# A change to a kernel

A Trainium2 kernel in raw Bass. Each change is traced through the code before it is run; then its result is given, and at the end why.

## The inputs

From the reference program:

~~~python
D_MODEL = 1024
BATCH = 1
SEQ = 256
DEPTH = 2
CHUNK = 64
Q_BLOCK = 128
MEM_LEN = 256
A_HEADS = 8
A_HEAD_DIM = 64
A_LEFT_CHUNKS = 8
A_BAND = (A_LEFT_CHUNKS + 1) * CHUNK
A_REL_MIN = -(CHUNK - 1)
A_REL_MAX = 256
A_REL_SIZE = A_REL_MAX - A_REL_MIN + 1
B_HEADS = 8
B_Q_LORA = 384
B_KV_LORA = 256
B_NOPE = 64
B_ROPE = 32
B_V = 64
ROPE_BASE = 10000.0
C_HEADS = 8
C_HEAD_DIM = 64
N_BRANCHES = 3
BRANCH_WIDTH = 512
A_COLS = 3 * A_HEADS * A_HEAD_DIM
B_COLS = B_Q_LORA + B_KV_LORA + B_ROPE
C_COLS = 3 * C_HEADS * C_HEAD_DIM
GATE_COLS = N_BRANCHES * D_MODEL
IN_COLS = A_COLS + B_COLS + C_COLS + C_HEADS + GATE_COLS
XA_HEADS = 4
XA_HEAD_DIM = 128
FFN_HIDDEN = ((8 * D_MODEL // 3 + 255) // 256) * 256
LN_EPS = 1e-5
RMS_EPS = 1e-6
CTX_LEN = 256
GRID_W = 64
A_WIDTH = 512
A_GROUPS = 4
CHUNK_2 = 128
B_QK_DIM = 64
B_V_DIM = 2 * B_QK_DIM
B_WIDTH = B_HEADS * B_V_DIM
QK_COLS = 2 * B_HEADS * B_QK_DIM
ROPE_THETA = 10000.0
C_WIDTH = 512
CONV_W = 3
N_BRANCH = 3
A_U = 0
def setup_inputs(seed=0):
    out = dict(first_inputs(seed))
    for name, value in second_inputs(seed + 1).items():
        if name != "x":
            out[name + "_2"] = value
    return out
def setup_inputs(seed=0):
    import zlib
    import numpy as np
    out = dict(_drawn_inputs(seed))
    spreads = {}
    factors = {'b_gate': 8.0,
     'b_q_norm': 8.0,
     'b_kv_norm': 8.0,
     'norm1_g_2': 4.497,
     'norm2_g_2': 18.791,
     'sgu_ln_g_2': 49.944,
     'sgu_b_2': 49.648,
     'q_norm_g_2': 29.551,
     'k_norm_g_2': 34.774,
     'lam_q1_2': 3.299,
     'lam_k1_2': 200.0,
     'lam_q2_2': 6.346,
     'lam_k2_2': 200.0,
     'subln_g_2': 200.0,
     'ffn_conv_b_2': 20.447}
    for name, (base, spread) in spreads.items():
        noise = np.random.default_rng([zlib.crc32(name.encode()), seed]).standard_normal(out[name].shape)
        drawn = base * np.exp(spread * noise) if base else spread * noise
        out[name] = __import__('jax').numpy.asarray(drawn.astype(out[name].dtype))
    for name, factor in factors.items():
        out[name] = (out[name] * factor).astype(out[name].dtype)
    return out
~~~

## The kernel

This version passes the check below. Parts that the changes do not touch are left out, as marked.

~~~python
from collections import Counter
from contextlib import ExitStack
import numpy as np
import concourse.bass as bass
from concourse import mybir
F32, F32R, I32, BF16 = mybir.dt.float32, mybir.dt.float32r, mybir.dt.int32, mybir.dt.bfloat16
ALU, ACT, AX = mybir.AluOpType, mybir.ActivationFunctionType, mybir.AxisListType
P, D, T, L = 128, 1024, 256, 2
KD = D // P
CH = 512
SLOTS, RAWS, UNIT = 4, 7, 1024
FFN = 2816
NCH = FFN // 256
LN_EPS, RMS_EPS = 1e-5, 1e-6
ALPHA = (2 * L) ** 0.25
# ... lines 16 to 43 left out
Q2, K2, VL, VC, YB, MG, GB, S2 = 0, 8, 24, 32, 40, 48, 56, 64
# ... lines 45 to 59 left out
        for k0 in (0, KD // 2):
# ... lines 61 to 70 left out
    for half in range(2):
# ... lines 72 to 74 left out
def stream(v):
# ... lines 76 to 95 left out
    def chunk(w, c, kn=KD, k=0, kper=2, width=CH):
        for j in range(k, k + kn, kper):
            unit(w, [(i, c) for i in range(j, j + kper)], width)
    def wide(w, kn, k=0):
# ... lines 100 to 103 left out
        for half in range(2):
            unit(w, [(kn - 2, half * CH), (kn - 1, half * CH)], CH)
    paired = {n: v[n].reshape(L, D, 2, NCH, 256).swapaxes(2, 3).reshape(L, D, 2 * FFN) for n in ("ffn_w_gu", "ffn_up_2")}
    for l in range(L):
# ... lines 108 to 135 left out
        first = len(units)
# ... lines 137 to 202 left out
    def next(self, sem, n=1, view=""):
        self.seen[(sem.name, view)] += n
        return self.seen[(sem.name, view)]
    def ahead(self, sem, n=1, view=""):
        return self.seen[(sem.name, view)] + n
    def skip(self, sem, n=1, view=""):
# ... lines 209 to 215 left out
def build(nc, a, split, n_first):
# ... lines 217 to 219 left out
    with ExitStack() as ctx:
# ... lines 221 to 223 left out
        in_both = ctx.enter_context(nc.sbuf_tensor("in_both", [P, 2, KD * T], F32R))
        in_hi, in_lo = in_both[:, 0, :], in_both[:, 1, :]
        Z = sb("Z", 72 * T)
        br_hi, br_lo = sb("br_hi", 16 * T, F32R), sb("br_lo", 16 * T, F32R)
# ... lines 228 to 244 left out
        lin = ctx.enter_context(nc.psum_tensor("lin", [P, 2, 2 * CH], F32))
        aux = ctx.enter_context(nc.psum_tensor("aux", [P, 4, CH], F32))
        def sem(name):
            return ctx.enter_context(nc.semaphore(name))
        hi_ready = sem("hi_ready")
        lo_pool = sem("lo_pool")
        units_used = sem("units_used")
        x_ready = sem("x_ready")
        x_hi = sem("x_hi")
        first_hi = sem("first_hi")
        inputs_ready = sem("inputs_ready")
        resid_ready = sem("resid_ready")
# ... lines 257 to 266 left out
        tiles_done = sem("tiles_done")
# ... lines 268 to 327 left out
        kv_landed = sem("kv_landed")
        lam_sum = sem("lam_sum")
        lam_exp = sem("lam_exp")
        sgu_landed = sem("sgu_landed")
# ... lines 332 to 337 stand in the diff
        out_sent = sem("out_sent")
        x_landed = [sem(f"x_landed{i}") for i in range(2)]
        ctx_landed = sem("ctx_landed")
        const_landed = sem("const_landed")
# ... lines 342 to 349 left out
        lin_free = [sem(f"lin_free{i}") for i in range(2)]
        def zt(i, n=1):
            return Z[:, i * T:(i + n) * T]
# ... lines 353 to 356 left out
        def half(h):
            return slice(h * 4 * T, (h + 1) * 4 * T)
# ... lines 359 to 414 left out
        def quarter(q):
            return slice(q * CH, (q + 1) * CH)
# ... lines 417 to 426 left out
        def _(sp):
            t = Count()
            sp.dma_start(x[:, half(0)], a["x_t"][:, half(0)]).then_inc(x_landed[0], 16)
            between = {0: ((x[:, half(1)], a["x_t"][:, half(1)], x_landed[1]), (silc[:, :], a["c_pair"], c_landed)),
# ... lines 431 to 443 left out
            for q in range(4):
                sp.wait_ge(out_ready, t.next(out_ready, 2))
                sp.dma_start(a["out"][:, quarter(q)], x[:, quarter(q)]).then_inc(out_sent, 16)
# ... lines 447 to 455 left out
        def _(pe):
            t = Count()
            n = [0, 0]
            ident, ones = c1[:, 0:128], c1[:, 128:256]
# ... lines 460 to 481 left out
            def feature_units(p, kn=KD, kper=2, base=0, src=None, width=CH, tiles=((0, P), (P, P), (2 * P, P), (3 * P, P)), fresh=(),
                              after=()):
                xh, xl = src or (in_hi, in_lo)
                pe.wait_ge(lin_free[p], t.next(lin_free[p]))
                for k0 in range(0, kn, kper):
                    wh, wl, low = next_unit()
                    runs = [(k,) for k in range(k0, k0 + kper)] if len(fresh) == KD else [range(k0, k0 + kper)]
                    for i, ks in enumerate(runs):
                        if len(fresh) == KD and ks == (0,):
                            pe.wait_ge(first_hi, t.next(first_hi))
                            for j, (c, w) in enumerate(tiles):
                                pe.matmul(lin[0:w, p, j * T:(j + 1) * T], wh[:, c:c + w], tile(xh, base), start=(j % 2 == 0), stop=False,
                                          skip_group_check=True)
                            low_part(low)
                            for j, (c, w) in enumerate(tiles):
                                low_product(lin[0:w, p, j * T:(j + 1) * T], wl[:, c:c + w], tile(xh, base), False)
                            pe.wait_ge(inputs_ready, t.next(inputs_ready))
                            for j, (c, w) in enumerate(tiles):
                                low_product(lin[0:w, p, j * T:(j + 1) * T], wh[:, c:c + w], tile(xl, base), False)
                            continue
                        for k in ks:
                            if k in fresh:
                                pe.wait_ge(inputs_ready, t.next(inputs_ready))
                            for j, (c, w) in enumerate(tiles):
                                c += (k - k0) * width
                                high_product(lin[0:w, p, j * T:(j + 1) * T], wh[:, c:c + w], tile(xh, base + k), tile(xl, base + k),
                                             k == 0 and j % 2 == 0)
                        if i == 0:
                            low_part(low)
                        for k in ks:
                            for j, (c, w) in enumerate(tiles):
                                c += (k - k0) * width
                                mm = low_product(lin[0:w, p, j * T:(j + 1) * T], wl[:, c:c + w], tile(xh, base + k), k == kn - 1)
                    mm.then_inc(units_used, 1)
                    if k0 // kper in after:
                        after[k0 // kper]()
                    yield
            def feature_chunk(*args, **kw):
                run(feature_units(*args, **kw))
            def token_product(out, xh, xl, wh, wl, start, stop):
                token_high(out, xh, xl, wh, start)
                return token_low(out, xh, wl, stop)
            def token_high(out, xh, xl, wh, start):
                pe.matmul(out, xh, wh, start=start, stop=False, skip_group_check=True)
# ... lines 526 to 535 stand in the diff
                        if len(fresh) == KD and ks == (0,):
                            pe.wait_ge(first_hi, t.next(first_hi))
                            halves = [(lin[:, p, tt * CH:(tt + 1) * CH], slice(tt * P, (tt + 1) * P)) for tt in range(2)]
                            for out, s in halves:
                                pe.matmul(out, xh[:, s], wh[:, 0:CH], start=True, stop=False, skip_group_check=True)
                            low_part(low)
                            for out, s in halves:
                                token_low(out, xh[:, s], wl[:, 0:CH], False)
                            pe.wait_ge(inputs_ready, t.next(inputs_ready))
                            for out, s in halves:
                                token_low(out, xl[:, s], wh[:, 0:CH], False)
                            continue
                        for k in ks:
                            if k in fresh:
# ... lines 550 to 564 stand in the diff
                    yield
            def token_chunk(*args, **kw):
                run(token_units(*args, **kw))
            def wide_unit(out, k, kn, src):
                xh, xl = src
                wh, wl, low = next_unit()
                for j in range(KD):
                    high_product(out(j), wh[:, j * P:(j + 1) * P], tile(xh, k), tile(xl, k), k == 0 and j % 2 == 0)
                low_part(low)
                for j in range(KD):
                    mm = low_product(out(j), wl[:, j * P:(j + 1) * P], tile(xh, k), k == kn - 1)
# ... lines 576 to 578 left out
            def last_blocks(out, k, h, src, between=None):
                xh, xl = src
                wh, wl, low = next_unit()
                low_part(low)
                for c in range(4):
# ... lines 584 to 599 stand in the diff
                for q in range(2):
                    pe.wait_ge(resid_ready, t.next(resid_ready))
                    for k in (2 * q, 2 * q + 1):
                        mm = pe.matmul(shares[32 * k:32 * k + 32, :], ones[:, 0:32], x[:, k * T:(k + 1) * T], start=True, stop=True)
                mm.then_inc(shares_done, 1)
            def late_means():
                for q in range(2, 4):
                    pe.wait_ge(resid_ready, t.next(resid_ready))
# ... lines 608 to 613 left out
            def group_squares(tiles, first, last, squared=sq_ready):
                for q in range(first, last):
                    pe.wait_ge(squared, t.next(squared))
                    for k in (2 * q, 2 * q + 1):
                        rows = slice(32 * (k % 4), 32 * (k % 4) + 32)
# ... lines 619 to 633 left out
            def gate_up(p, after=()):
                pe.wait_ge(lin_free[p], t.next(lin_free[p]))
                for k0 in (0, KD // 2):
                    wh, wl, low = next_unit()
# ... lines 638 to 648 left out
            def ffn(after=(), context_norm=False, between=None):
                def down(c):
                    if c != 1:
                        pe.wait_ge(hid_lo, t.next(hid_lo))
                    wh, wl, low = next_unit()
# ... lines 654 to 685 left out
            def modulation_units(p=1):
                pe.wait_ge(lin_free[p], t.next(lin_free[p]))
# ... lines 688 to 719 left out
            def transposes(g):
                first, second = prob(g)
# ... lines 722 to 753 left out
            def forget_queries():
                pe.wait_ge(f_sum, t.next(f_sum))
                pe.wait_ge(lin_free[0], t.next(lin_free[0]))
# ... lines 757 to 760 left out
            def forget_keys(part):
                pe.wait_ge(lin_free[0], t.next(lin_free[0]))
# ... lines 763 to 766 left out
            def first_fill():
# ... lines 768 to 776 left out
                for u in range(3):
                    wh, wl, low = next_unit()
                    low_part(low)
                    for s in range(2):
                        p, k = divmod(2 * u + s, 3)
                        if k == 0:
                            pe.wait_ge(lin_free[p], t.next(lin_free[p]))
# ... lines 784 to 789 left out
                pe.wait_ge(lin_free[0], t.next(lin_free[0]))
                pe.wait_ge(q_rope, t.next(q_rope))
                wh, wl, low = next_unit()
# ... lines 793 to 800 left out
                pe.wait_ge(lin_free[1], t.next(lin_free[1]))
                pe.wait_ge(q_rope, t.next(q_rope))
                wh, wl, low = next_unit()
# ... lines 804 to 842 left out
            def first_layer(l, fill):
# ... lines 844 to 898 left out
                pe.wait_ge(lin_free[1], t.next(lin_free[1]))
# ... lines 900 to 946 left out
            def rms():
# ... lines 948 to 962 left out
                pe.wait_ge(lin_free[0], t.ahead(lin_free[0]))
# ... lines 964 to 966 left out
            def qk_transposes(c, free=None):
                pe.wait_ge(qk_turned, t.next(qk_turned))
                if free:
                    pe.wait_ge(free, t.ahead(free))
# ... lines 971 to 992 left out
            def diff_transposes(n, kts):
                pe.wait_ge(probs_ready, t.next(probs_ready))
                for kt in range(kts):
                    c = n % 2 * CH + kt * P
                    mm = pe.transpose(aux[:, 2, kt * P:(kt + 1) * P], probs[:, c:c + P], ident)
# ... lines 998 to 1009 left out
                if tt == 1:
                    t.skip(yb_taken)
            def second_fill():
                for p in (0, 1, 0):
# ... lines 1014 to 1023 stand in the diff
                    for tt in range(2):
                        c = h % 2 * T + tt * P
# ... lines 1026 to 1031 stand in the diff
                    if stored:
                        pe.wait_ge(kv_landed, t.next(kv_landed, 32))
                    diff_scores(0, kts)
                start()
                token_chunk(1)
                token_chunk(0, after={2: spatial_mix})
                for c in range(4):
                    token_chunk((c + 1) % 2, after={2: lambda: qk_transposes(c, ya_ready if c == 1 else None)})
                token_chunk(1, after={1: first_scores})
                fill = second_fill()
                for n in range(STEPS):
                    advance(fill, DIFF_BEFORE_T[n])
                    diff_transposes(n, kts)
                    if n + 1 < STEPS:
# ... lines 1046 to 1057 stand in the diff
            pe.wait_ge(setup_done, t.next(setup_done))
            fill = None
            for l in range(L):
                fill = first_layer(l, fill)
            def normed_chunk():
                rms()
                feature_chunk(0, fresh=TILES)
            def latent_sums():
                pe.wait_ge(qk_done, t.ahead(qk_done, 0))
                group_squares(MG, 0, 4)
            second_layer(2, False, lambda: None)
            rms()
            token_chunk(0, fresh=TILES)
            token_chunk(1, after={2: lambda: qk_transposes(2)})
            token_chunk(0, after={2: lambda: qk_transposes(3), 3: latent_sums})
            token_chunk(1, after={0: lambda: token_var(0), 1: lambda: spread_inverse(0)})
            for l in range(L):
                second_layer(4, True, normed_chunk if l else lambda: feature_chunk(0, fresh=TILES), l == 1)
        @block.scalar
        def _(act):
            t = Count()
            n = [0]
            def hi_part():
                i = n[0]
                n[0] += 1
                if i < n_units and split[i]:
# ... lines 1084 to 1086 left out
                    act.activation(whi[s % SLOTS][:, :], raw[i % RAWS][:, :], ACT.Copy).then_inc(hi_ready, 1)
            def hi_parts(count):
                for _ in range(count):
                    hi_part()
# ... lines 1091 to 1096 left out
            def evacuate(p, count, dst, src=None, func=ACT.Copy, scale=1.0, more=0):
                hi_parts(count)
                units_done(more)
                act.activation(dst, lin[:, p, :] if src is None else src, func, scale=scale).then_inc(lin_free[p], 1)
            def input_hi(dst, src):
                act.wait_ge(x_ready, t.next(x_ready))
                act.activation(dst, src, ACT.Copy).then_inc(x_hi, 1)
# ... lines 1104 to 1110 left out
            def squares(first, last):
                for q in range(first, last):
                    act.wait_ge(centred, t.next(centred))
                    act.activation(zt(LNSQ + 2 * q, 2), x[:, quarter(q)], ACT.Square).then_inc(sq_ready, 1)
            def normal_hi(name, l, k):
                b = l * NP1 + P1[name + "_b"] + k
                act.wait_ge(x_ready, t.next(x_ready))
                act.activation(in_hi[:, k * T:(k + 1) * T], normal_tile(k), ACT.Identity, bias=par1_all[:, b:b + 1]).then_inc(x_hi if k else first_hi, 1)
# ... lines 1119 to 1121 left out
            def latent_square(q):
                act.activation(zt(MG + 2 * q, 2), x[:, quarter(q)], ACT.Square).then_inc(sq_ready, 1)
# ... lines 1124 to 1128 left out
            def transposed(n, e=0):
                act.wait_ge(trans_done, t.next(trans_done))
                act.activation(probs_tr(e)[:, 0:n], aux[:, 2 + e, 0:n], ACT.Copy).then_inc(pt_ready, 1)
            def output_hi(tile, count, b=3):
                act.wait_ge(pv_done, t.next(pv_done, count))
                act.activation(br_hi[:, tile * T:(tile + 1) * T], aux[:, b, 0:T], ACT.Copy).then_inc(y_hi, 1)
            def gate_units(p, br, d):
# ... lines 1136 to 1141 left out
                i.then_inc(lin_free[p], 1)
                act.drain().then_inc(gate_ready, 1)
                yield
            def first_fill():
                yield from units(3)
# ... lines 1147 to 1149 left out
                yield from units(3)
                evacuate(1, 1, zt(LAT, 4))
                yield
                yield from units(1)
                hi_part()
                units_done()
                act.activation(zt(LAT + 4, 2), lin[:, 0, 0:2 * T], ACT.Copy)
# ... lines 1157 to 1163 left out
                act.preload_act_table(ACT.Exp)
                yield
                hi_part()
                input_hi(br_hi[:, LATB * T:(LATB + 5) * T], zt(LAT, 5))
                yield
                yield from units(1)
                evacuate(1, 1, zt(CQ, 4), scale=64 ** -0.5)
                yield
                hi_part()
                act.wait_ge(f_abs, t.next(f_abs))
                e = zt(TMP + 1)[0:NH]
# ... lines 1175 to 1180 stand in the diff
                act.activation(zt(BQ, 4)[0:64], lin[0:64, 0, :], ACT.Copy, scale=96 ** -0.5).then_inc(lin_free[0], 1)
                yield
                hi_part()
                units_done()
                act.activation(zt(BQ + 4, 4)[0:64], lin[0:64, 1, :], ACT.Copy, scale=96 ** -0.5).then_inc(lin_free[1], 1)
                act.wait_ge(kr_done, t.next(kr_done))
                act.activation(three(zt(BK, 8), 8)[64:128], over(zt(TMP + 3)[64:128], 8, 64), ACT.Copy)
# ... lines 1188 to 1194 left out
                act.activation(out[0:64, 0:8:2], keys[0:64], ACT.Copy)
                act.activation(out[0:64, 1:8:2], keys[64:128], ACT.Copy).then_inc(lin_free[1], 1)
                act.drain().then_inc(b_qk, 1)
                yield
                yield from units(3)
# ... lines 1200 to 1202 left out
                yield from units(3)
# ... lines 1204 to 1207 left out
                for i, (kind, n, d) in enumerate(LATE):
                    if kind == "gate":
                        yield from gate_units((i + 1) % 2, n, d)
                    else:
                        yield from units(2)
            def first_layer(l):
# ... lines 1214 to 1242 left out
                act.activation(br_hi[:, 0:8 * T], zt(MEM, 8), ACT.Copy).then_inc(x_hi, 1)
# ... lines 1244 to 1266 left out
                for q in range(4):
                    if last:
                        act.activation(zt(MG + 2 * q, 2), context[:, quarter(q)], ACT.Square).then_inc(ctx_sq, 1)
# ... lines 1270 to 1280 left out
            def memory_heads():
# ... lines 1282 to 1298 left out
                act.activation(ytok[:, 2 * P:3 * P], lin[:, 0, 0:P], ACT.Copy).then_inc(mod_row, 1)
# ... lines 1300 to 1302 left out
            def norm_with_modulation(l, name, split=True):
# ... lines 1304 to 1321 left out
                act.activation(ytok[:, 2 * P:3 * P], lin[:, 1, 0:P], ACT.Copy).then_inc(mod_row, 1)
            def ffn(conv, context_norm=False):
                def first_tiles(units):
# ... lines 1325 to 1331 left out
                    base = GB if conv else 0
                    act.activation(zt(base + 8, 2), src, ACT.Silu).then_inc(glu_ready, 1)
                    act.wait_ge(hid_f32, t.next(hid_f32))
                    act.activation(br_hi[:, 0:2 * T], zt(base + 12, 2), ACT.Copy).then_inc(hid_hi, 1)
                def hidden(c, units, behind=0):
# ... lines 1337 to 1346 left out
                    act.activation(hidden_tile(br_hi, c), gated_tile(p), ACT.Copy).then_inc(hid_hi, 1)
# ... lines 1348 to 1362 left out
            def modulated_hi(l, shift, k):
                act.wait_ge(x_ready, t.next(x_ready))
                act.activation(in_hi[:, k * T:(k + 1) * T], scaled_tile(k), ACT.Identity, bias=mod[l][:, shift + k:shift + k + 1]).then_inc(x_hi if k else first_hi, 1)
            def rms(l, x, shift, then=None):
                for tiles in PARTS:
                    act.wait_ge(resid2, t.next(resid2, len(tiles)))
                    s = slice(tiles[0] * T, (tiles[-1] + 1) * T)
                    act.activation(zt(MG + tiles[0], len(tiles)), x[:, s], ACT.Square).then_inc(sq_ready, 1)
# ... lines 1371 to 1391 left out
            def qk_out(c, rotate, side=None):
                act.wait_ge(qk_trans, t.next(qk_trans))
                dst = three(zt(Q2 + 4 * c, 4), 4) if c < 2 else key_tiles(c - 2, (0 if rotate else 1) if side is None else side)
                act.activation(dst, three(wide_aux(1 - c % 2), 4), ACT.Copy,
                               scale=1.0 if rotate else qk_gain[:, c // 2:c // 2 + 1]).then_inc(qk_done, 1)
            def diff_exps(n, kts):
                act.wait_ge(maxed, t.next(maxed))
                for m in range(2):
                    s = aux[:, m, 0:kts * P]
                    act.activation(s, s, ACT.Exp, bias=stat(n, "minus")[:, m:m + 1], accum_out=stat(n, "total")[:, m:m + 1])
                act.drain().then_inc(exp_done, 1)
            def gates_out(p, dst):
                units_done()
                act.activation(dst, lin[:, p, :], ACT.Sigmoid).then_inc(lin_free[p], 1)
                act.drain().then_inc(gate_ready, 1)
            def second_fill():
                yield from units(3)
# ... lines 1409 to 1411 left out
                yield from units(4)
                yield from units(4)
                for i in range(4):
                    hi_part()
                    if i == 0:
                        input_hi(br_hi[:, 12 * T:16 * T], lin[:, 0, :])
                    yield
                    yield from units(2)
                    hi_part()
# ... lines 1421 to 1426 stand in the diff
                act.dma_start(zt(S2, 2), a["sgu_w"][l * P:(l + 1) * P, :]).then_inc(sgu_landed, 16)
                act.dma_start(zt(S2 + 2, 2), a["sgu_b"][l:l + 1, :].to_broadcast([P, CH])).then_inc(sgu_landed, 16)
                act.dma_start(zt(S2 + 4, 2), a["lam"][l:l + 1, :].to_broadcast([P, CH])).then_inc(sgu_landed, 16)
                if rotate and l == 1:
# ... lines 1431 to 1434 left out
                hi_parts(4)
# ... lines 1436 to 1441 left out
                qk_chunk(0, value_std, None, lambda: input_hi(br_hi[:, 0:4 * T], wide_aux(0)))
# ... lines 1443 to 1449 left out
                hi_parts(2)
# ... lines 1451 to 1453 left out
                act.activation(small[:, 18:20], small[:, 16:18], ACT.Exp).then_inc(lam_exp, 1)
                hi_parts(3)
# ... lines 1456 to 1468 left out
                hi_parts(1)
                act.wait_ge(yb_sum, t.next(yb_sum))
                act.activation(head_root, small[:, 160:176], ACT.Sqrt, scale=2.0 ** -16).then_inc(yb_std, 1)
                hi_parts(3)
                gates_out(1, zt(GB, 4))
                for h in range(2):
                    act.wait_ge(yb_trans, t.next(yb_trans))
                    act.activation(br_hi[:, (4 + 4 * h) * T:(8 + 4 * h) * T], wide_aux(h), ACT.Copy,
# ... lines 1477 to 1488 stand in the diff
            for p in range(2):
                act.sem_inc(lin_free[p], 1)
            act.dma_start(ytok[:, 0:T].bitcast(I32), a["positions"].to_broadcast([P, T])).then_inc(pos_landed, 16)
            input_hi(in_hi[:, half(0)], x[:, half(0)])
            hi_part()
            input_hi(in_hi[:, half(1)], x[:, half(1)])
            hi_parts(SLOTS - 1)
# ... lines 1496 to 1499 left out
            act.activation(silc_wide[:, :].rearrange("p (k s) -> p k s", s=WIDE)[:, :, 2 * (TURN - 1):2 * TURN],
                           silc[:, :].rearrange("p (k s) -> p k s", s=2), ACT.Copy).then_inc(silu_ready, 1)
# ... lines 1502 to 1504 left out
            act.preload_act_table(ACT.Gelu_apprx_tanh)
# ... lines 1506 to 1537 left out
        def _(dve):
# ... lines 1539 to 1543 left out
            def tt_(dst, a0, b0, op):
                return dve.tensor_tensor(dst, a0, b0, op)
# ... lines 1546 to 1564 left out
            def input_lo(dst, src, hi):
                dve.wait_ge(x_hi, t.next(x_hi))
                tt_(dst, src, hi.bitcast(F32), ALU.subtract).then_inc(inputs_ready, 1)
            def half_lo(h, src):
                input_lo(in_lo[:, half(h)], src[:, half(h)], in_hi[:, half(h)])
            def split_halves(src, scale=None, shift=None):
                for h in range(2):
                    if scale:
                        scale(h)
                        settle()
                    if h == 1:
                        half_lo(0, src)
                    if shift:
# ... lines 1578 to 1596 stand in the diff
                for q in range(4):
                    tt_(three(x[:, quarter(q)], 2), three(x[:, quarter(q)], 2), over(mean_out, 2), ALU.subtract).then_inc(centred, 1)
            def inverse_std():
                dve.wait_ge(std_ready, t.next(std_ready))
                dve.reciprocal(token_inverse, token_std).then_inc(inverse_ready, 1)
            def quarter_lo(q, src):
                input_lo(in_lo[:, quarter(q)], src, in_hi[:, quarter(q)])
            def scale_tiles(name, l):
                dve.wait_ge(inverse_wide, t.next(inverse_wide))
                for k in range(KD + 1):
                    if k < KD:
                        if k > 2:
                            settle()
                        dve.scalar_tensor_tensor(normal_tile(k), x[:, k * T:(k + 1) * T], par1(name + "_g", l, k), inverse_out(1),
                                                 ALU.mult, ALU.mult).then_inc(x_ready, 1)
                    if k:
                        o, shift = slice((k - 1) * T, k * T), par1(name + "_b", l, k - 1)
                        done = x_hi if k > 1 else first_hi
                        dve.wait_ge(done, t.next(done))
                        dve.scalar_tensor_tensor(in_lo[:, o], normal_tile(k - 1), shift, in_hi[:, o].bitcast(F32),
                                                 ALU.add, ALU.subtract).then_inc(inputs_ready, 1)
                        dve.tensor_scalar(x[:, o], normal_tile(k - 1), shift, None, ALU.add)
                settle()
            def scale_shift(name, l, between):
                dve.wait_ge(inverse_wide, t.next(inverse_wide))
                for q in range(4):
                    tt_(three(scaled(q), 2), three(x[:, quarter(q)], 2), over(inverse_out(1), 2), ALU.mult)
                    settle()
                    for k in (2 * q, 2 * q + 1):
                        dve.tensor_scalar(x[:, k * T:(k + 1) * T], scaled(q)[:, k % 2 * T:(k % 2 + 1) * T], par1(name + "_g", l, k),
                                          par1(name + "_b", l, k), ALU.mult, ALU.add)
# ... lines 1628 to 1635 left out
            def unit_bias(l, c):
                modulation_bias(l, 4 * c, lin[:, 1, CH:CH + 16], 8).then_inc(lin_free[1], 1)
# ... lines 1638 to 1661 left out
            def output_lo(tile, b=3):
                dve.wait_ge(y_hi, t.next(y_hi))
                s = slice(tile * T, (tile + 1) * T)
                tt_(br_lo[:, s], aux[:, b, 0:T], br_hi[:, s].bitcast(F32), ALU.subtract).then_inc(y_lo_done, 1)
            def latent_norm(l):
# ... lines 1667 to 1674 left out
                i.then_inc(lin_free[0], 1)
                settle().then_inc(x_ready, 1)
            def latent_lo():
                dve.wait_ge(x_hi, t.next(x_hi))
                s = slice(LATB * T, (LATB + 5) * T)
                tt_(br_lo[:, s], zt(LAT, 5), br_hi[:, s].bitcast(F32), ALU.subtract).then_inc(lat_lo, 1)
# ... lines 1681 to 1695 left out
            def forget_sum():
                dve.wait_ge(f_log, t.next(f_log))
                settle()
                dve.tensor_tensor_scan(zt(TMP + 3)[0:NH], zt(TMP + 1)[0:NH], zt(TMP + 2)[0:NH], 0.0, ALU.add, ALU.subtract).then_inc(f_sum, 1)
# ... lines 1700 to 1704 left out
            def forget_queries():
                dve.wait_ge(f_query, t.next(f_query))
                copy(small[:, 112:128], lin[:, 0, 0:16]).then_inc(lin_free[0], 1)
                settle()
            def forget_tiles(part):
# ... lines 1710 to 1718 left out
                i.then_inc(lin_free[0], 1)
# ... lines 1720 to 1763 left out
            def gated_branch(br, d, p, done):
# ... lines 1765 to 1768 left out
                tt_(gate, gate, lin[:, p, :], ALU.mult).then_inc(lin_free[p], 1)
            def first_layer(l):
# ... lines 1771 to 1798 left out
                tt_(two[:, half(1)], two[:, half(1)], lin[:, 0, :], ALU.add).then_inc(lin_free[0], 1)
                dve.wait_ge(gate_ready, t.next(gate_ready, 2))
                for d in range(2):
# ... lines 1802 to 1806 left out
                    settle().then_inc(x_ready, 1)
                    psum_lo(d, 1 - d)
                    settle().then_inc(lin_free[1 - d], 1)
# ... lines 1810 to 1875 left out
            def context_quarter(q):
# ... lines 1877 to 1881 left out
                settle().then_inc(x_ready, 1)
            def ffn(l, conv, context_norm=False):
# ... lines 1884 to 1896 left out
                def first_tiles():
                    if conv:
                        chunk_done(4)
                        convolved([lin_tile(0, i) for i in range(4)], [zt(GB + i) for i in range(4)],
                                  [par2("ffn_conv", l, 4 * i, 4) for i in range(4)]).then_inc(lin_free[0], 1)
# ... lines 1902 to 1907 left out
                    base = GB if conv else 0
                    h = zt(base + 12, 2)
                    tt_(h, zt(base + 8, 2), value, ALU.mult).then_inc(hid_f32, 1)
                    if conv:
                        settle()
                    else:
                        settle().then_inc(lin_free[0], 1)
                    dve.wait_ge(hid_hi, t.next(hid_hi))
                    tt_(br_lo[:, 0:2 * T], h, br_hi[:, 0:2 * T].bitcast(F32), ALU.subtract).then_inc(hid_lo, 1)
                def hidden(c, count):
# ... lines 1918 to 1935 left out
                    tt_(hidden_tile(br_lo, c), h, hidden_tile(br_hi, c).bitcast(F32), ALU.subtract).then_inc(hid_lo, 1)
                    settle().then_inc(lin_free[p], 1)
# ... lines 1938 to 1947 left out
                if context_norm:
                    for q in range(4):
                        quarter_lo(q, ctx_scaled[:, quarter(q)])
            def layer_params(l, stream):
# ... lines 1952 to 1957 left out
                for i, (sc, g) in enumerate(((8, "norm1"), (32, "norm2"))):
                    dve.scalar_tensor_tensor(mscale[l][:, 8 * i:8 * i + 8], mod[l][:, sc:sc + 8], 1.0, par2(g, l, 0, 8), ALU.add, ALU.mult)
                settle()
            def psum_lo(h, p):
                input_lo(in_lo[:, half(h)], lin[:, p, :], in_hi[:, half(h)])
            def rms_modulate(l, x, i, shift):
                inverse_std()
                dve.wait_ge(inverse_wide, t.next(inverse_wide))
                for k in range(KD + 1):
                    if k < KD:
                        if k > 2:
                            settle()
                        dve.scalar_tensor_tensor(scaled_tile(k), x[:, k * T:(k + 1) * T], mscale[l][:, 8 * i + k:8 * i + k + 1], inverse_out(0),
                                                 ALU.mult, ALU.mult).then_inc(x_ready, 1)
                    if k:
                        o = slice((k - 1) * T, k * T)
                        done = x_hi if k > 1 else first_hi
                        dve.wait_ge(done, t.next(done))
                        dve.scalar_tensor_tensor(in_lo[:, o], scaled_tile(k - 1), mod[l][:, shift + k - 1:shift + k], in_hi[:, o].bitcast(F32),
                                                 ALU.add, ALU.subtract).then_inc(inputs_ready, 1)
                settle()
            def copy_shares():
                dve.wait_ge(shares_done, t.next(shares_done))
# ... lines 1981 to 1988 stand in the diff
                settle()
            def maps(ap, tt):
                return ap[:, tt * CH:(tt + 1) * CH].rearrange("p (n d) -> p n d", d=64)
            def part(ap, tt, s):
# ... lines 1993 to 2003 left out
            def qk_chunk(c, rotate, then=None):
# ... lines 2005 to 2008 left out
                dve.tensor_reduce(qk_squares, probs[:, 0:2 * CH].rearrange("p (n d) -> p n d", d=64), AX.X, ALU.add).then_inc(qk_ss, 1)
# ... lines 2010 to 2025 left out
                if rotate:
                    for s in range(2):
                        i = tt_(ys[:, :, s], zs[:, :, 1 - s], scale.to_broadcast([P, 16, 32]), ALU.mult)
                    i.then_inc(lin_free[p], 1)
                else:
                    tt_(y.rearrange("p (n d) -> p n d", d=64), z.rearrange("p (n d) -> p n d", d=64), scale.to_broadcast([P, 16, 64]),
                        ALU.mult).then_inc(lin_free[p], 1)
# ... lines 2033 to 2035 left out
            def conv_taps(l, tap):
# ... lines 2037 to 2044 left out
                if tap == 2:
                    i.then_inc(lin_free[1], 1)
                settle()
            def second_fill(l):
# ... lines 2049 to 2063 left out
                settle().then_inc(x_ready, 1)
                yield
                for i in range(4):
# ... lines 2067 to 2069 left out
                    if i == 0:
                        dve.wait_ge(x_hi, t.next(x_hi))
                        s = slice(12 * T, 16 * T)
                        tt_(br_lo[:, s], lin[:, 0, :], br_hi[:, s].bitcast(F32), ALU.subtract).then_inc(lin_free[0], 1)
# ... lines 2074 to 2081 left out
                    if i < 2:
                        tt_(out, lin[:, 0, :], gate, ALU.mult).then_inc(lin_free[0], 1)
                    else:
                        tt_(lin[:, 0, :], lin[:, 0, :], gate, ALU.mult)
                        settle()
                        tt_(out, lin[:, 0, :], out, ALU.add).then_inc(lin_free[0], 1)
                    settle()
                    yield
            def diff_heads(l, kts):
# ... lines 2091 to 2095 left out
                def combine(n):
# ... lines 2097 to 2104 left out
                    dve.scalar_tensor_tensor(p, aux[:, 1, 0:kts * P], ratio[:, 1:2], p, ALU.mult, ALU.add).then_inc(probs_ready, 1)
# ... lines 2106 to 2128 left out
            def second_layer(l, x, kts, rotate, coming=None, done=resid2):
# ... lines 2130 to 2136 left out
                dve.tensor_reduce(small[:, 16:18], three(probs[:, 0:P], 2), AX.X, ALU.add).then_inc(lam_sum, 1)
# ... lines 2138 to 2154 left out
                settle().then_inc(lin_free[1], 1)
# ... lines 2156 to 2162 left out
                settle().then_inc(x_ready, 1)
                def gating_lo():
                    dve.wait_ge(x_hi, t.next(x_hi))
                    tt_(br_lo[:, 0:4 * T], wide_aux(0), br_hi[:, 0:4 * T].bitcast(F32), ALU.subtract).then_inc(ya_ready, 1)
# ... lines 2167 to 2182 left out
                dve.tensor_scalar(var, var, 2.0 ** 10 / P, RMS_EPS, ALU.mult, ALU.add).then_inc(yb_sum, 1)
# ... lines 2184 to 2189 left out
                for tt in range(2):
                    n = slice(8 * tt, 8 * tt + 8)
# ... lines 2192 to 2194 left out
                for h in range(2):
                    o = slice((4 + 4 * h) * T, (8 + 4 * h) * T)
                    dve.wait_ge(yb_hi, t.next(yb_hi))
                    dve.scalar_tensor_tensor(br_lo[:, o], wide_aux(h), small[:, 20:21], br_hi[:, o].bitcast(F32),
                                             ALU.mult, ALU.subtract).then_inc(yb_ready, 1)
                lo_parts(4)
                for d in range(2):
                    p = 1 - d
                    chunk_done(4)
# ... lines 2204 to 2211 stand in the diff
                gated_residual(l, x, 16)
                copy_shares()
                rms_modulate(l, x, 1, 24)
                if coming is not None:
# ... lines 2216 to 2225 left out
            for h in range(2):
                dve.wait_ge(x_landed[h], t.next(x_landed[h], 16))
                settle().then_inc(x_ready, 1)
# ... lines 2229 to 2232 left out
            rows = slice(64, 128)
            whole, turns = aux[rows, 0, 0:T], aux[rows, 1, 0:T]
            ang, r = probs[rows, T:2 * T], probs[rows, 0:T]
            column = {name: c1[rows, C1[name]:C1[name] + 1] for name in ("invf", "sign", "quarter", "turn")}
# ... lines 2237 to 2243 left out
            dve.tensor_scalar(turns, ang, 1 / pi2, column["quarter"], ALU.mult, ALU.add)
# ... lines 2245 to 2282 left out
def shape_constants():
# ... lines 2284 to 2287 left out
    half = 16
# ... lines 2289 to 2315 left out
def kernel(**inputs):
# ... lines 2317 to 2345 left out
    args = {n: nc.dram_tensor(f"in_{n}", w.shape, mybir.dt.from_np(w.dtype), kind="ExternalInput").ap()
            for n, w in data.items()}
    args["out"] = nc.dram_tensor("out_x", (P, KD * T), F32, kind="ExternalOutput").ap()
    args["kv_store"] = nc.dram_tensor("kv_store", (P, 16 * T), F32, kind="Internal").ap()
# ... lines 2350 to 2353 left out
~~~

## The check

Each version is built for the chip and then run in the instruction-level simulator with its race detector on. The run must end, and the outputs must be finite and agree with the reference within bounds. A version can fail by a data race, a semaphore race, a deadlock, NaN or inf, wrong values, a read of memory that it has not written, or a refusal by the build. The simulator fills memory that was never written with NaN and refuses most reads of bytes that still belong to an earlier tile.

## Change 1, to the kernel above

~~~diff
--- before.py
+++ after.py
@@ -332,6 +332,7 @@
         yb_sum = sem("yb_sum")
         yb_std = sem("yb_std")
         yb_norm = sem("yb_norm")
+        merged, merged_trans = sem("merged"), sem("merged_trans")
         yb_trans = sem("yb_trans")
         yb_hi = sem("yb_hi")
         out_ready = sem("out_ready")
@@ -526,10 +527,10 @@
                 pe.matmul(out, xl, wh, start=False, stop=False, skip_group_check=True)
             def token_low(out, xh, wl, stop):
                 return pe.matmul(out, xh, wl, start=False, stop=stop, skip_group_check=True)
-            def token_units(p, src=None, after=(), fresh=()):
+            def token_units(p, src=None, after=(), fresh=(), kn=KD, base=0):
                 xh, xl = src or (in_hi, in_lo)
                 pe.wait_ge(lin_free[p], t.next(lin_free[p]))
-                for k0 in range(0, KD, 2):
+                for k0 in range(0, kn, 2):
                     wh, wl, low = next_unit()
                     runs = [(k,) for k in (k0, k0 + 1)] if len(fresh) == KD else [(k0, k0 + 1)]
                     for i, ks in enumerate(runs):
@@ -550,15 +551,15 @@
                                 pe.wait_ge(inputs_ready, t.next(inputs_ready))
                             w = slice((k - k0) * CH, (k - k0 + 1) * CH)
                             for tt in range(2):
-                                s = slice(k * T + tt * P, k * T + (tt + 1) * P)
+                                s = slice((base + k) * T + tt * P, (base + k) * T + (tt + 1) * P)
                                 token_high(lin[:, p, tt * CH:(tt + 1) * CH], xh[:, s], xl[:, s], wh[:, w], k == 0)
                         if i == 0:
                             low_part(low)
                         for k in ks:
                             w = slice((k - k0) * CH, (k - k0 + 1) * CH)
                             for tt in range(2):
-                                s = slice(k * T + tt * P, k * T + (tt + 1) * P)
-                                mm = token_low(lin[:, p, tt * CH:(tt + 1) * CH], xh[:, s], wl[:, w], k == KD - 1)
+                                s = slice((base + k) * T + tt * P, (base + k) * T + (tt + 1) * P)
+                                mm = token_low(lin[:, p, tt * CH:(tt + 1) * CH], xh[:, s], wl[:, w], k == kn - 1)
                     mm.then_inc(units_used, 1)
                     if k0 // 2 in after:
                         after[k0 // 2]()
@@ -584,16 +585,18 @@
                     for i in range(2):
                         w = slice(i * CH + c * P, i * CH + (c + 1) * P)
                         mm = product(out(4 * h + c), wh[:, w], wl[:, w], tile(xh, k + i), tile(xl, k + i), False, i == 1)
-                    if c == 1:
+                    if c == 1 or (h and c == 2):
                         mm.then_inc(tiles_done, 1)
-                        if h and between:
-                            between()
+                    if c == 1 and h and between:
+                        between()
                 mm.then_inc(units_used, 1)
-            def mixer_out(between=None):
+            def mixer_out(between=None, second_half=None):
                 for k in range(KD - 2):
                     if k in (0, KD // 2):
                         pe.wait_ge(inputs_ready, t.next(inputs_ready))
                     wide_unit(aux_tile, k, KD, (in_hi, in_lo))
+                    if k == 1 and second_half:
+                        second_half()
                 for h in range(2):
                     last_blocks(aux_tile, KD - 2, h, (in_hi, in_lo), between)
             def early_means():
@@ -1014,10 +1017,10 @@
                     yield from feature_units(p)
                 for base, ready in ((0, ya_ready), (12, yc_ready)):
                     for d in range(2):
-                        yield from feature_units(1)
+                        yield from token_units(1)
                         if d == 0:
                             pe.wait_ge(ready, t.next(ready))
-                        yield from feature_units(0, 4, base=base, src=(br_hi, br_lo))
+                        yield from token_units(0, (br_hi, br_lo), kn=4, base=base)
             def branch_transposes():
                 pe.wait_ge(yb_norm, t.next(yb_norm))
                 for h in range(NH):
@@ -1026,6 +1029,15 @@
                         mm = pe.transpose(aux[:, h // 2, c:c + P], Z[:, (YB + tt * 4) * T + h * P:(YB + tt * 4) * T + (h + 1) * P], ident)
                     if h % 4 == 3:
                         mm.then_inc(yb_trans, 1)
+            def merged_transposes(d):
+                p = 1 - d
+                pe.wait_ge(merged, t.next(merged))
+                pe.wait_ge(lin_free[p], t.next(lin_free[p]))
+                for j in range(4):
+                    for tt in range(2):
+                        c = (MG + 4 * d) * T + tt * CH + j * P
+                        mm = pe.transpose(lin[:, p, j * T + tt * P:j * T + (tt + 1) * P], Z[:, c:c + P], ident)
+                mm.then_inc(merged_trans, 1)
             def second_layer(kts, rotate, start, stored=False):
                 def first_scores():
                     pe.wait_ge(qk_done, t.ahead(qk_done, 0))
@@ -1046,12 +1058,12 @@
                         diff_scores(n + 1, kts)
                     advance(fill, DIFF_BEFORE_V[n])
                     diff_values(n, kts)
-                feature_chunk(1, after={3: branch_transposes})
-                feature_chunk(0)
+                token_chunk(1, after={3: branch_transposes})
+                token_chunk(0)
                 pe.wait_ge(yb_ready, t.next(yb_ready, 2))
-                feature_chunk(1, base=4, src=(br_hi, br_lo))
-                feature_chunk(0, base=4, src=(br_hi, br_lo))
-                mixer_out()
+                token_chunk(1, (br_hi, br_lo), base=4)
+                token_chunk(0, (br_hi, br_lo), base=4, after={1: lambda: merged_transposes(0)})
+                mixer_out(second_half=lambda: merged_transposes(1))
                 rms()
                 ffn()
             pe.sem_inc(units_used, SLOTS)
@@ -1175,6 +1187,7 @@
                 act.activation(e, e, ACT.Exp, scale=-1.0)
                 act.drain()
                 act.activation(e, e, ACT.Ln, bias=eps[0:NH, 2:3]).then_inc(f_log, 1)
+                act.preload_act_table(ACT.Exp)
                 yield
                 hi_part()
                 units_done()
@@ -1421,6 +1434,9 @@
                     gates_out(1, zt(S2 + 4 * (i % 2), 4))
                     yield
                     yield from units(2)
+            def merged_hi(d):
+                act.wait_ge(merged_trans, t.next(merged_trans))
+                act.activation(in_hi[:, half(d)], lin[:, 1 - d, :], ACT.Copy).then_inc(x_hi, 1)
             def second_layer(l, x, kts, rotate, normed=None):
                 if normed is not None:
                     rms(l, x, 0, ACT.Gelu_apprx_tanh)
@@ -1477,12 +1493,12 @@
                                    scale=small[:, 20:21]).then_inc(yb_hi, 1)
                 hi_parts(4)
                 gates_out(0, zt(GB + 4, 4))
+                hi_parts(6)
+                merged_hi(0)
                 hi_parts(4)
-                input_hi(in_hi[:, half(0)], lin[:, 1, :])
-                hi_parts(4)
-                input_hi(in_hi[:, half(1)], lin[:, 0, :])
+                merged_hi(1)
                 act.preload_act_table(ACT.Sqrt)
-                hi_parts(7)
+                hi_parts(5)
                 rms(l, x, 24, ACT.Silu)
                 ffn(True)
                 hi_parts(1)
@@ -1578,19 +1594,25 @@
                         shift(h)
                     settle().then_inc(x_ready, 1)
                 half_lo(1, src)
-            def quarters_done(first):
+            def tiles_landed(h):
                 dve.wait_ge(tiles_done, t.next(tiles_done))
-                yield first
+                yield (4 * h, 4 * h + 1)
+                if h:
+                    dve.wait_ge(tiles_done, t.next(tiles_done))
+                    yield (6,)
                 chunk_done(1)
-                yield first + 1
+                yield (7,) if h else (2, 3)
             def residual(src, free=None):
                 for h in range(2):
-                    for q in quarters_done(2 * h):
-                        i = dve.scalar_tensor_tensor(x[:, quarter(q)], x[:, quarter(q)], ALPHA, src(q), ALU.mult, ALU.add)
-                        if free and q % 2:
+                    for ks in tiles_landed(h):
+                        s = slice(ks[0] * T, (ks[-1] + 1) * T)
+                        o = ks[0] % 2 * T
+                        i = dve.scalar_tensor_tensor(x[:, s], x[:, s], ALPHA, src(ks[0] // 2)[:, o:o + len(ks) * T], ALU.mult, ALU.add)
+                        if free and ks[-1] % 4 == 3:
                             i.then_inc(free[h], 1)
-                        settle().then_inc(resid_ready, 1)
-                        if q == 2:
+                        if ks[-1] % 2:
+                            settle().then_inc(resid_ready, 1)
+                        if ks == (4, 5):
                             copy_shares()
             def centre():
                 dve.wait_ge(mean_ready, t.next(mean_ready))
@@ -1981,8 +2003,8 @@
                 copy(share_copy, shares).then_inc(shares_ready, 1)
             def gated_residual(l, x, gate, done=resid2):
                 for h in range(2):
-                    for q in quarters_done(2 * h):
-                        for k in (2 * q, 2 * q + 1):
+                    for ks in tiles_landed(h):
+                        for k in ks:
                             xs = x[:, k * T:(k + 1) * T]
                             dve.scalar_tensor_tensor(xs, aux[:, k // 2, (k % 2) * T:(k % 2 + 1) * T], mod[l][:, gate + k:gate + k + 1], xs,
                                                      ALU.mult, ALU.add).then_inc(done, 1)
@@ -2204,8 +2226,8 @@
                     dve.wait_ge(gate_ready, t.next(gate_ready))
                     tt_(lin[:, p, :], lin[:, p, :], zt(GB + 4 * d, 4), ALU.mult)
                     settle()
-                    tt_(lin[:, p, :], lin[:, p, :], zt(MG + 4 * d, 4), ALU.add)
-                    settle().then_inc(x_ready, 1)
+                    tt_(zt(MG + 4 * d, 4), lin[:, p, :], zt(MG + 4 * d, 4), ALU.add).then_inc(lin_free[p], 1)
+                    settle().then_inc(merged, 1)
                     psum_lo(d, p)
                     settle().then_inc(lin_free[p], 1)
                 lo_parts(6)
~~~

### Trace

1. The hunks, in order.
- a. New semaphores `merged`, `merged_trans`.
- b. `token_units` gains `kn`, `base`; slices move to `(base + k) * T`; stop flag at `kn - 1`.
- c. `last_blocks`: extra `tiles_done` increment at `h and c == 2`; `mixer_out` gains `second_half`.
- d. PE `second_fill`: gates and branch products become token-major in `lin`.
- e. `merged_transposes(d)`: reads `zt(MG + 4d, 4)`, writes `lin[:, 1-d]`, waits `merged`, `lin_free`.
- f. PE `second_layer`: four token chunks; transposes placed in `after={1}` and in `mixer_out`.
- g. ACT: one table preload; `merged_hi(d)`; `hi_parts` 4, 4, 7 become 6, 4, 5.
- h. DVE: `tiles_landed` replaces `quarters_done` in both residuals.
- i. DVE merge: sum goes to `zt(MG + 4d, 4)`, increments `lin_free[p]` and `merged`; `x_ready` increment dropped.

2. Hunks b, d, f: unit counts and layout. `feature_units(0, 4, ...)` used 2 units and 2 yields; `token_units(kn=4)` runs k0 = 0, 2: again 2. Both read weights at `(k - k0) * CH`. With base 12, k = 3, tt = 1 the slice ends at 15·256 + 256 = 16 T, the end of `br_hi`. With base 4, k = 7 it ends at 12 T. Each tt half of `lin[:, p]` is 512 fp32, one bank, and `k == 0` starts each once; the Trainium skill, "PSUM — Partial Sum Buffer", has a start clear only the bank it writes, so tt = 1 leaves tt = 0's group alone. Gate and branch both come out as [token, tt·512 + feature], so `tt_(out, lin[:, 0, :], gate, ALU.mult)`, the add into `out` and the merge stay elementwise consistent. Is a per-partition bias applied to these gates? `gates_out` is a plain Sigmoid without bias. DVE lines 2067–2069 and 2074–2080 are left out.

3. Hunks c, h: `tiles_done`. Per pair of `last_blocks`: h = 0 increments at c = 1; h = 1 at c = 1 and c = 2: three. `tiles_landed` waits once for h = 0, twice for h = 1: three. At c = 2, h = 0 no increment; at c = 3 only `units_used`, so no matmul carries two. `residual`: groups (0,1), (2,3), (4,5), (6,), (7,). `resid_ready` fires for last index 1, 3, 5, 7: four as before. `free[h]` fires at 3 and 7. For (7,): `o = T`, `src(3)[:, 256:512]`, correct indices. Counts agree.

4. What memory is tile j? The unchanged line in `gated_residual` reads `aux[:, k // 2, (k % 2) * T:(k % 2 + 1) * T]`. `aux` is [P, 4, 512] fp32, one 2 KiB bank per index, so tiles 6 and 7 share bank 3: columns 0:256 and 256:512. `wide_unit` starts on `j % 2 == 0` only, which confirms two tiles per bank.

5. Run `last_blocks` with h = 1. c = 0, 1 finish tiles 4, 5 (bank 2) and increment `tiles_done`; before the change DVE then read bank 2 while PE wrote bank 3. Now c = 2 finishes tile 6 and increments `tiles_done`. c = 3 follows at once: `product(out(7), ...)` twice, writing bank 3, with no wait in the loop (`between` runs at c = 1 only). DVE passes the second wait, yields (6,) and issues `scalar_tensor_tensor(xs, aux[:, 3, 0:T], ...)` over all 128 partitions. Does anything separate this read from the tile 7 matmuls? `chunk_done(1)` stands after `yield (6,)`, so it guards only tile 7. The bytes are disjoint, but the same skill page says a PE write and a VectorE read in one bank and quadrant collide even at different columns, with an error and wrong reads, and that PSUM is guarded by bank. The pair is unordered on every call: each layer norm residual of the first layers (first at layer 0) and each gated residual. This is a bank conflict, concurrent by construction.

6. Hunks e, i: `lin_free`. Per d, DVE now increments `lin_free[p]` twice and PE adds one wait per p. Semaphore `lin_free[1]`, d = 0: chunk at base 4 consumes count n; the add increments n+1, awaited by `merged_transposes(0)`; after `psum_lo` n+2, awaited by the next user. For p = 0 the transposes come inside `mixer_out`, after `token_chunk(0)` took its wait; order matches. The add reads `lin` and writes Z; `merged` follows a `settle()`, so Z is complete before the transpose. `psum_lo` waits `x_hi`, raised by `merged_hi` after `merged_trans`, so ACT and DVE reads of `lin` are serialised. `x_ready` loses two increments and two waits (`input_hi` gone): balanced.

7. Transpose indices. d = 0, j = 3, tt = 1: c = 48 T + 512 + 384, features 384–511 of tokens 128–255, landing at `lin[:, 1, 896:1024]`: feature tile 3, token half 1. That is the `in_hi[:, half(0)]` layout. Operands are fp32 SBUF with `ident`, output fp32 PSUM, 128 columns within a bank. During `merged_transposes(0)` the open group is in `lin[:, 0]`, other banks. During `merged_transposes(1)` the open groups are in `aux`. No written-bits are disturbed.

8. Deadlock through the weight stream? Let u be the first unit of `token_chunk(1, base=4)`. ACT runs `SLOTS - 1` or so ahead; old code reached `input_hi(half 0)` 4 parts after `gates_out(0)`, needing chunk u..u+3 done. New `merged_hi(0)` is 6 parts later and needs units up to u+5 done: the same lead. `merged_hi(1)` after 4 more needs u+9 (mixer k = 1): same lead. Total 15 both ways. DVE: d = 0 does `chunk_done(4)`, then blocks in `psum_lo(0)` until PE has run u+4, u+5. For d = 1, DVE blocks in `psum_lo(1)` until PE has run u+8, u+9; where their low parts come from is left out. Old code: mixer k = 0..3 ran before the second `inputs_ready`. The bodies of `chunk_done`, `lo_parts`, `low_part` and `split` are left out; no finding rests on them.

9. Does `merged_hi(0)` overwrite `in_hi` too early? The last readers are the gate chunks, complete before `merged_trans` since matmuls finish in program order (Trainium skill, "TensorE: Matmul & The Clock Gate"). `merged_hi(1)` writes half 1 while mixer k = 2, 3 read half 0: disjoint. Later squares into `zt(MG)` wait `resid2`, which follows the mixer. The table preload moves no data.

10. Weighing. Counts, indices and layouts close. The stream lead in step 8 is open only on unseen lines and would be met after the first layers. The read of tile 6 in `aux` bank 3 against the tile 7 matmuls is unordered on every schedule and comes first, in layer 0's residual if its source is `aux`, otherwise in the first gated residual. The forecast is a data race by PSUM bank conflict.

Verdict before the run: it fails with a data race (chance of passing: 22 in 100).

### Result

The version failed with a data race.

~~~text
PsumBankConflict: PSUM bank conflict (core 0): DVE READ(aux) and the earlier PE WRITE(aux) both use PSUM bank 7, partitions 0-31, and nothing orders them: the earlier instruction is PE instruction #2169 and engine DVE is only synchronized with PE instructions through #2163.
Prior Instruction I-5957 :  PE Matmult out=[dt.float32@aux_set+1792:[[2048, 128], [1, 256]]] in=[dt.float32r@in_both_set+1792:[[4096, 128], [1, 256]], dt.float32r@wlo2_set+896:[[1024, 128], [1, 128]]] start_tensor_calc=False stop_tensor_calc=True tile_size=(128, 128) tile_position=(0, 0)  update:S[units_used]++1
Current Instruction I-27965 : DVE TensorScalarPtr wait:S[tiles_done]>=3 out=[dt.float32@x_set+1536:[[2048, 128], [1, 256]]] in=[dt.float32@x_set+1536:[[2048, 128], [1, 256]], 1.4142135623730951, dt.float32@aux_set+1536:[[2048, 128], [1, 256]]] op0=AluOpType.mult reverse0=False op1=AluOpType.add reverse1=False apply_transpose=False is_tensor_scalar_addr=False is_scalar_tensor_tensor=True is_tensor_tensor_scan=False negate_second_output=False 
~~~

## Trying a fix

Step 5 found it: DVE, past `tiles_done>=3`, reads tile 6 (`aux_set+1536`) while PE #2169 writes tile 7 (`aux_set+1792`), both bank 7, with DVE synchronized only through #2163. Both tiles must wait for `chunk_done(1)`; `tiles_landed` serves both residuals, so one cure there covers them.

~~~diff
--- before.py
+++ after.py
@@ -586,5 +586,5 @@
                         w = slice(i * CH + c * P, i * CH + (c + 1) * P)
                         mm = product(out(4 * h + c), wh[:, w], wl[:, w], tile(xh, k + i), tile(xl, k + i), False, i == 1)
-                    if c == 1 or (h and c == 2):
+                    if c == 1:
                         mm.then_inc(tiles_done, 1)
                     if c == 1 and h and between:
@@ -1598,9 +1598,6 @@
                 dve.wait_ge(tiles_done, t.next(tiles_done))
                 yield (4 * h, 4 * h + 1)
-                if h:
-                    dve.wait_ge(tiles_done, t.next(tiles_done))
-                    yield (6,)
                 chunk_done(1)
-                yield (7,) if h else (2, 3)
+                yield (4 * h + 2, 4 * h + 3)
             def residual(src, free=None):
                 for h in range(2):
~~~

Each bank's two tiles are now read only after both are written: two `tiles_done` increments meet two waits, and `chunk_done(1)` covers tiles 6 and 7. The group (6, 7) gives `o = 0` and a full-quarter slice; `resid_ready` still rises four times and `free[1]` once. Token-major branches and merged transposes stay. The main risk is a fault hidden later, such as the weight-stream lead around `merged_transposes(1)`, whose bodies are left out; the counts printed make it unlikely. Chance of passing: 85 in 100.

The patched version passed the check.

The pass confirms that `chunk_done(1)`, whose body is left out, orders the bank's reads after both tiles, and shows no hidden fault; the patched version was not run on a chip. It cures the fault and gives up tile 6's early release. "Both tiles must wait for `chunk_done(1)`" is too strong: any wait that holds both reads until tile 7's last matmul is done would order them. "whose bodies are left out" fits the stream helpers; `merged_transposes` is printed.

## Why change 1 failed

The rule comes from the Trainium skill, "PSUM — Partial Sum Buffer": two engines in one bank and quadrant collide even at disjoint columns, so PSUM is guarded by bank. Before the change, `quarters_done` released two tiles, one whole bank, at a time. The early read touched one bank while PE wrote the next, and the second pair waited for `chunk_done(1)`.

On a chip, an overlap raises `PSUM_COLLISION` and mostly gives wrong reads; how often these two overlap is not run.

The trace in hindsight. Step 5 decided it, on the bank layout of step 4; both hold. The result settles step 10's open point: the constant 1.414 (`ALPHA`) and the wait on `tiles_done` show that a `residual` call reads `aux`. Step 5's claim about every layer-norm residual rested on `src`, which is left out; the message confirms it for this call only. The role of `chunk_done(1)` also rested on a left-out body. Step 8's doubt about the stream lead rested on left-out lines; the patched version keeps the merge and transposes and ends in the simulator, so no deadlock arises there. Step 2 left the gate lines unseen, and that pass found no wrong values.

To carry over. When a change signals a PSUM result earlier or in finer pieces, map each released piece to its 2 KiB bank. Check that no matmul after the increment still writes that bank and quadrant, even at other columns, unless a wait orders that matmul after the read or holds the read until that matmul is done.
